# A change to a kernel

A Trainium2 kernel in raw Bass. Each change is traced through the code before it is run; then its result is given, and at the end why.

## The inputs

From the reference program:

~~~python
D_MODEL = 1024
BATCH = 1
SEQ = 512
DEPTH = 1
CHUNK = 64
D_MIX = D_MODEL
SSD_HEADS = 8
SSD_HEAD_DIM = 64
SSD_INNER = SSD_HEADS * SSD_HEAD_DIM
SSD_GROUPS = 2
SSD_STATE = 128
CONV_WIDTH = 4
SSD_CONV_DIM = SSD_INNER + 2 * SSD_GROUPS * SSD_STATE
ATT_HEADS = 8
ATT_HEAD_DIM = 64
ATT_INNER = ATT_HEADS * ATT_HEAD_DIM
Q_BLOCK = 128
N_EXPERT_GROUPS = 4
EXPERTS_PER_GROUP = 4
N_EXPERTS = N_EXPERT_GROUPS * EXPERTS_PER_GROUP
TOP_K = 2
D_FF_EXPERT = 512
DEEPNORM_ALPHA = (2.0 * DEPTH) ** 0.25
DEEPNORM_BETA = (8.0 * DEPTH) ** -0.25
LN_EPS = 1e-5
RMS_EPS = 1e-5
IN_SIZES = (SSD_INNER, SSD_CONV_DIM, SSD_HEADS, ATT_INNER, ATT_INNER, ATT_INNER, ATT_HEADS)
D_IN_PROJ = SSD_INNER + SSD_CONV_DIM + SSD_HEADS + 3 * ATT_INNER + ATT_HEADS
DEPTH_2 = 2
N_MIXERS = 2
N_ATTN_LAYERS = (DEPTH_2 + 1) // 2
N_RWKV_LAYERS = DEPTH_2 // 2
DA_HEADS = 8
DA_HEAD_DIM = D_MODEL // (2 * DA_HEADS)
DA_QBLOCK = 128
RW_HEAD = 64
RW_HEADS = D_MODEL // RW_HEAD
RW_GN_EPS = 64e-5
def setup_inputs(seed=0):
    out = dict(first_inputs(seed))
    for name, value in second_inputs(seed + 1).items():
        if name != "x":
            out[name + "_2"] = value
    return out
def setup_inputs(seed=0):
    import zlib
    import numpy as np
    out = dict(_drawn_inputs(seed))
    spreads = {}
    factors = {'conv_b': 3.993,
     'router_group_b': 5.462,
     'router_expert_b': 5.397,
     'attn_subln_g_2': 6.278,
     'rw_w1_2': 8.0,
     'rw_w2_2': 8.0,
     'rw_a0_2': 5.613,
     'rw_k_k_2': 8.0,
     'rw_k_a_2': 8.0,
     'rw_lnx_g_2': 22.646,
     'rw_lnx_b_2': 23.475,
     'moe_rg_b_2': 6.131,
     'moe_re_b_2': 6.286}
    for name, (base, spread) in spreads.items():
        noise = np.random.default_rng([zlib.crc32(name.encode()), seed]).standard_normal(out[name].shape)
        drawn = base * np.exp(spread * noise) if base else spread * noise
        out[name] = __import__('jax').numpy.asarray(drawn.astype(out[name].dtype))
    for name, factor in factors.items():
        out[name] = (out[name] * factor).astype(out[name].dtype)
    return out
~~~

## The kernel

This version passes the check below. Parts that the changes do not touch are left out, as marked.

~~~python
from contextlib import ExitStack
import numpy as np
import concourse.bass as bass
from concourse import mybir
F32 = mybir.dt.float32
I32 = mybir.dt.int32
U32 = mybir.dt.uint32
ALU = mybir.AluOpType
ACT = mybir.ActivationFunctionType
AX = mybir.AxisListType.X
P = 128
T = 512
D = 1024
NT = T // P
NK = D // P
CH = 512
SLOTS = 6
# ... lines 18 to 21 left out
HEADS = 8
HD = 64
# ... lines 24 to 30 left out
SCALE = HD ** -0.5
LAMBDA_INIT = 0.8 - 0.6
DA_HEADS = 8
RC = 64
NC_R = T // RC
# ... lines 36 to 39 left out
    def __init__(self, sem):
        self.sem = sem
        self.total = 0
    def take(self, n):
        base = self.total
# ... lines 45 to 47 left out
    def __init__(self, eng, steps):
        self.eng, self.steps = eng, steps
# ... lines 50 to 53 left out
def build(nc, a, out, stop=None):
    ctx = ExitStack()
    with ctx:
        def sb(name, cols, dt=F32):
            return ctx.enter_context(nc.sbuf_tensor(name, [P, cols], dt))
        def signal(name):
            return Signal(ctx.enter_context(nc.semaphore(name)))
        ring = sb("ring", SLOTS * NK * CH)
        x_tok = sb("x_tok", NT * D)[:, :].rearrange("p (j d) -> p j d", j=NT)
        xt_mem = sb("xt_mem", NK * T)
        xT = xt_mem[:, :].rearrange("p (k t) -> p k t", k=NK)
        arena = sb("arena", 16448)
# ... lines 66 to 68 left out
        ps = ctx.enter_context(nc.psum_tensor("ps", [P, 8, 512], F32))
# ... lines 70 to 72 left out
        ident, mask_qk, mask_sq, before, ones, low_ts, low_st, upto_st = (const(n) for n in range(8))
# ... lines 74 to 78 left out
        def view(mem, at, *shape):
            n = int(np.prod(shape))
            v = mem[:, at:at + n]
            if len(shape) == 2:
                return v.rearrange("p (a b) -> p a b", a=shape[0])
            if len(shape) == 3:
                return v.rearrange("p (a b c) -> p a b c", a=shape[0], b=shape[1])
            return v
        def slot(n):
            return ring[:, n * NK * CH:(n + 1) * NK * CH]
# ... lines 89 to 92 left out
        consts = signal("consts_ready")
# ... lines 94 to 99 left out
        pool_chain = signal("pool_chain")
        ln_done = signal("ln_done")
        stat = signal("variance_ready")
        sq = signal("deviation_ready")
# ... lines 104 to 120 left out
        mixer_at, moe_at = [], []
# ... lines 122 to 147 left out
        def stream_mixer(sp, first, last):
            for n in range(first, last):
                if n - SLOTS in used:
                    sp.wait_ge(*used[n - SLOTS])
                if stream[n] is not None:
                    load_chunk(sp, n)
                else:
                    l = max(i for i in range(3) if moe_at[i] <= n)
                    load_expert_chunk(sp, l, (n - moe_at[l]) // 3, (n - moe_at[l]) % 3, n)
# ... lines 157 to 175 left out
        mean_var = view(small, 0, 32)
# ... lines 177 to 401 left out
        CB_AT = (0, 512, 896, 1152)
# ... lines 403 to 572 left out
        def attention_stage(n_comp, q, k, v, dv_head, put, lam=None, forget=False):
# ... lines 574 to 583 left out
            with nc.Block() as block:
                @block.tensor
                def _(pe):
                    def scores(n):
                        h, j = n // NT, n % NT
                        for c in range(n_comp):
# ... lines 590 to 592 left out
                            for lo, hi in ((j * P, (j + 1) * P), (0, j * P))[0:1 + (j > 0)]:
                                part = score(n, c)[:, lo:hi]
# ... lines 595 to 601 left out
                    def turn(n):
                        pe.wait_ge(dve_b.sem, n0 + n + 1)
                        if n >= 2:
                            pe.wait_ge(act_b.sem, c0 + n - 1)
                        for i in range(n % NT + 1):
                            ins = pe.transpose(ps[:, 4 + n % 2, i * P:(i + 1) * P],
                                               prob[n % 2][0][:, i * P:(i + 1) * P], ident)
                        ins.then_inc(tr.sem, 1)
# ... lines 610 to 627 left out
                def _(act):
                    for s in range(jobs + 2):
                        if s < jobs:
                            for c in range(n_comp):
# ... lines 632 to 634 left out
                                act.activation(prob[s % 2][c][:, 0:width(s)], score(s, c), ACT.Exp,
                                               bias=st[:, s % 2, 2 + c:3 + c], scale=SCALE,
# ... lines 637 to 673 left out
        def moe_stage(l, alpha, g_src, b_src, last):
            E, EPG = n_experts[l], n_experts[l] // 4
            G = 4
# ... lines 677 to 680 left out
            at = [400]
# ... lines 682 to 688 left out
            first, pick_g = take(NT), take(NT, G)
# ... lines 690 to 805 left out
            s_hit, s_got, s_rows, s_turned, s_xg, s_gu, s_silu, s_h, s_hturned, s_hT, s_down, s_y, s_stored, s_slots = (
                signal(f"{n}{l}").sem for n in (
# ... lines 808 to 810 left out
            c0 = moe_at[l]
# ... lines 812 to 817 left out
            with nc.Block() as block:
                @block.sync
                def _(sp):
                    with sp.Fori(0, pairs - 1) as i:
                        for e in range(2):
                            end = value(sp, bass.ds(2 * i + e + 1, 1))
                            sp.wait_ge(s_down, end)
                            for j in range(3):
                                load_expert_chunk(sp, l, 2 * i + 2 + e, j, c0 + 3 * e + j)
                    if l < 2:
                        for e in range(2):
                            sp.wait_ge(s_down, value(sp, slice(E - 1 + e, E + e)))
# ... lines 830 to 832 left out
                def _(pe):
# ... lines 834 to 848 left out
                    with pe.Fori(0, pairs) as i:
                        for e in range(2):
# ... lines 851 to 855 left out
                            start, end = value(pe, bass.ds(2 * i + e, 1), 0), value(pe, bass.ds(2 * i + e + 1, 1))
                            with pe.Fori(start, end) as g:
                                for n in range(first_chunk, first_chunk + 3):
                                    pe.wait_ge(arrived[n % SLOTS].sem, i * 16 + 16 * (n // SLOTS + 1))
# ... lines 860 to 868 left out
                                pe.transpose(ps[:, 3, 0:P], hidden, ident).then_inc(s_hturned, 1)
# ... lines 870 to 879 left out
                def _(act):
                    def take_rows():
                        act.activation(x_rows, ps[:, 0, 0:W].rearrange("p (h c) -> p h c", h=2), ACT.Copy).then_inc(s_rows, 1)
# ... lines 883 to 896 left out
                def _(dve):
                    def select(g):
# ... lines 899 to 901 left out
                        dve.tensor_tensor(hit, hit1, hit2, ALU.add).then_inc(s_hit, 1)
                        dve.tensor_scalar(slots_now, slots_now, float(BLK), None, ALU.subtract).then_inc(s_slots, 1)
# ... lines 904 to 907 left out
                    dve.memset(mean_var[:, 5:6], 0.0).then_inc(s_y, 1)
# ... lines 909 to 948 left out
        q2 = view(arena, 0, DA_HEADS, T)
# ... lines 950 to 955 left out
        def qkv_stage():
            first = mixer_at[1]
            m0, e0, l0 = mm.take(24), ev.take(24), loaded.take(32)
            for c in range(6):
                used[first + c] = (mm.sem, m0 + 4 * (c + 1))
# ... lines 961 to 963 left out
            with nc.Block() as block:
# ... lines 965 to 972 left out
                def _(pe):
                    for n in range(24):
# ... lines 975 to 977 left out
                        if j == 0:
                            wait_chunk(pe, first + c)
# ... lines 980 to 990 left out
                def _(act):
                    act.wait_ge(dve_a.sem, x0 + 1)
                    act.activation(sums, sums, ACT.Exp).then_inc(act_a.sem, 1)
                    for n in range(24):
                        c, j = n // 4, n % 4
                        act.wait_ge(mm.sem, m0 + n + 1)
                        dst = (q2, k2)[c // 2][:, 4 * (c % 2) + j, :] if c < 4 else v2[:, j, (c - 4) * CH:(c - 3) * CH]
                        act.activation(dst, ps[:, n % 8, :], ACT.Copy).then_inc(ev.sem, 1)
                @block.vector
                def _(dve):
# ... lines 1001 to 1003 left out
                    dve.tensor_reduce(sums, prods, AX, ALU.add).then_inc(dve_a.sem, 1)
# ... lines 1005 to 1007 left out
        def subln_stage():
            squares = view(xt_mem, 0, NT, D)
# ... lines 1010 to 1012 left out
            with nc.Block() as block:
                @block.scalar
                def _(act):
                    act.wait_ge(dve_a.sem, x0 + 1)
                    act.activation(ms, ms, ACT.Sqrt).then_inc(act_a.sem, 1)
                @block.vector
                def _(dve):
# ... lines 1020 to 1023 left out
                    dve.tensor_scalar(ms, ms, 1.0 / P, RMS_EPS, ALU.mult, ALU.add).then_inc(dve_a.sem, 1)
# ... lines 1025 to 1029 left out
        rT = view(arena, 0, NK, T)
        k3 = view(arena, NK * T, NK, T)
        v3 = view(arena, 2 * NK * T, NT, D)
        w2a2 = rows[:, 0:D]
        h_wa = rows[:, D:D + T]
        h_g = rows[:, D + T:D + 2 * T]
        h_g2 = small[0:GATE_LORA - P, 40:40 + T]
        N_PAR = 5
        K_K, K_A, R_K, W0, A0 = range(N_PAR)
        par = view(small, 552, N_PAR, NK)
        same_head = small[:, 592:720]
        def rkv_stage():
            first = mixer_at[2]
            mixes = {"w": 3, "a": 4, "g": 5, "r": 0, "k": 1, "v": 2}
            xx = view(arena, 3 * NK * T, NK, T)
            buf = {"w": view(arena, 2 * NK * T, NK, T), "a": k3}
# ... lines 1046 to 1050 left out
            jobs = ["w", "a", "g", "g2"] + [(n, c, j) for n in "rkv" for c in range(2) for j in range(4)]
            m0, e0, l0 = mm.take(28), ev.take(28), loaded.take(16 * 16)
            x0, c0 = dve_a.take(6), consts.take(1)
            for c in range(6):
                used[first + c] = (mm.sem, m0 + 4 + 4 * (c + 1))
# ... lines 1056 to 1062 stand in the diff
                        pool.dma_start(dst, src).then_inc(loaded.sem, 16)
                    with nc.allow_non_contiguous_dma("parameter columns"):
                        for n in range(6):
                            load(mu[:, n, :], a["rw_mu_2"][0][n].rearrange("(k p) -> p k", p=P))
# ... lines 1067 to 1069 left out
                        load(w2a2[0:64, :], a["rw_w2_2"][0])
                        load(w2a2[64:128, :], a["rw_a2_2"][0])
                        for n, src in ((K_K, "rw_k_k_2"), (K_A, "rw_k_a_2"), (W0, "rw_w0_2"), (A0, "rw_a0_2")):
                            load(par[:, n, :], a[src][0].rearrange("(k p) -> p k", p=P))
                        load(par[:, R_K, :], a["rw_r_k_2"][0].rearrange("h n -> (h n)").rearrange("(k p) -> p k", p=P))
                    link = Chain(pool, pool_chain)
                    link(pool.memset(same_head, 0.0))
                    pool.memset(same_head[0:HD, 0:HD], 1.0)
                    pool.memset(same_head[HD:P, HD:P], 1.0).then_inc(consts.sem, 1)
# ... lines 1079 to 1092 left out
                def _(pe):
                    pe.wait_ge(loaded.sem, l0 + 16 * 16)
                    order = list(mixes)
                    for n, job in enumerate(jobs):
                        if n >= 8:
                            pe.wait_ge(ev.sem, e0 + n - 7)
                        bank = ps[:, n % 8, :]
# ... lines 1100 to 1107 left out
                        else:
# ... lines 1109 to 1113 left out
                            for k in range(NK):
# ... lines 1115 to 1117 left out
                                else:
                                    ins = pe.matmul(bank, w[:, k, j * P:(j + 1) * P], xm[:, k, :],
# ... lines 1120 to 1122 left out
                def _(act):
                    for n, job in enumerate(jobs):
                        act.wait_ge(mm.sem, m0 + n + 1)
                        bank = ps[:, n % 8, :]
                        if n < 4:
                            dst, src, f = ((h_wa[0:64, :], bank[0:64, :], ACT.Tanh), (h_wa[64:128, :], bank[64:128, :], ACT.Copy),
                                           (h_g, bank, ACT.Sigmoid), (h_g2, bank[0:GATE_LORA - P, :], ACT.Sigmoid))[n]
                        else:
                            name, c, j = job
                            src, f = bank, ACT.Copy
# ... lines 1133 to 1260 stand in the diff
                        for u in range(8):
                            ins = pe.matmul(ps[:, 5 + u // 4, (u % 4) * P:(u % 4 + 1) * P], AKM[:, u, 0:P], QC[:, u, :],
                                            start=True, stop=True)
                        ins.then_inc(E["z"], 1)
                        pe.wait_ge(E["zc"], i + 1)
                        for u in range(8):
                            ins = pe.matmul(ps[:, 1 + u // 4, (u % 4) * P:(u % 4 + 1) * P], TT[:, u, :], Z[:, u, :],
# ... lines 1268 to 1394 stand in the diff
                        dve.memset(S[:, 0, :], 0.0).then_inc(E["mnc"], 1)
                        for c in range(1, NC_R):
# ... lines 1397 to 1410 stand in the diff
            by_tile = "p (c j v) -> p c j v"
            yc = arena[:, 0:NK * T].rearrange(by_tile, c=NK, j=NT)
            tmp = arena[:, NK * T:2 * NK * T].rearrange("p (n v) -> p n v", v=HD)
            tmp_c = arena[:, NK * T:2 * NK * T].rearrange(by_tile, c=NK, j=NT)
            g2a, g2b, ln_g, ln_b = (view(arena, 3 * NK * T + n * D, D) for n in range(4))
            bonus_all = view(rows, 128, NK, NT, 2)
            mean, var = view(rows, 0, 64), view(rows, 64, 64)
            l0, x0, a0, m0 = loaded.take(64), dve_a.take(1), act_a.take(1), mm.take(2 * NT)
            def by_channel(row):
                return row.rearrange("p (c v) -> p c v", c=NK).unsqueeze(2).to_broadcast([P, NK, NT, P])
# ... lines 1421 to 1427 stand in the diff
                                     (ln_g, a["rw_lnx_g_2"][0].partition_broadcast(P)),
                                     (ln_b, a["rw_lnx_b_2"][0].partition_broadcast(P))):
                        pool.dma_start(dst, src).then_inc(loaded.sem, 16)
                @block.tensor
# ... lines 1432 to 1439 left out
                def _(act):
                    act.wait_ge(dve_a.sem, x0 + 1)
                    act.activation(var, var, ACT.Sqrt, bias=eps_gn).then_inc(act_a.sem, 1)
# ... lines 1443 to 1470 left out
        def store_stage():
            o0 = stored.take(16)
            with nc.Block() as block:
                @block.sync
                def _(sp):
                    sp.dma_start(out[0].rearrange("(j p) d -> p j d", p=P), x_tok).then_inc(stored.sem, 16)
                    sp.wait_ge(stored.sem, o0 + 16)
# ... lines 1478 to 1540 left out
~~~

## The check

Each version is built for the chip and then run in the instruction-level simulator with its race detector on. The run must end, and the outputs must be finite and agree with the reference within bounds. A version can fail by a data race, a semaphore race, a deadlock, NaN or inf, wrong values, a read of memory that it has not written, or a refusal by the build. The simulator fills memory that was never written with NaN and refuses most reads of bytes that still belong to an earlier tile. The race detector takes semaphore waits and drains, with what follows from them, as order. Queue order serves between TensorE's matmuls and transposes, except in the row-tile case below; on another engine it does not order a compute instruction's write after an earlier compute instruction's read, whatever the distance. It also counts as data races, when nothing orders them, two engines on one PSUM bank and 32-partition quadrant, reads included; two matmuls from different row tiles of one tiling mode into one bank and quadrant; and two Pool instructions in which different Q7 cores both read or both write the same 16 partitions, the cores being counted from each operand's start partition. A wait on an engine's compute instruction covers its earlier compute instructions. Most reads of SBUF or PSUM bytes last written under another tensor's name are refused, padding included.

## Change 1, to the kernel above

~~~diff
--- before.py
+++ after.py
@@ -1056,7 +1056,7 @@
             with nc.Block() as block:
                 @block.sync
                 def _(sp):
-                    stream_mixer(sp, first + SLOTS, first + 11)
+                    stream_mixer(sp, first + SLOTS, first + 8)
                 @block.gpsimd
                 def _(pool):
                     def load(dst, src):
@@ -1133,128 +1133,148 @@
                             dst = v3[:, j, c * CH:(c + 1) * CH] if name == "v" else (rT if name == "r" else k3)[:, 4 * c + j, :]
                         act.activation(dst, src, f).then_inc(ev.sem, 1)
         def wkv_stage():
-            s = [view(arena, 3 * NK * T + n * T, T) for n in range(8)] + [view(xt_mem, n * T, T) for n in range(8)]
-            keep, logd, cum, decay, inv, before_d, lr, kk = s[0:8]
+            first = mixer_at[2]
+            mem = [slot((first + 2 + n) % SLOTS) for n in range(4)]
+            logd, lr, cum, before_d, inv, decay, kk, norm = (view(mem[0], n * T, T) for n in range(8))
+            XX = view(mem[1], 0, 8, 2 * P)
+            TT = view(mem[1], 16 * P, 8, P)
+            QC = view(mem[1], 24 * P, 8, P)
+            Z = view(mem[2], 0, 8, P)
+            MT = view(mem[2], 8 * P, NC_R, P)
+            NN = view(mem[2], 16 * P, NC_R, HD)
+            S = view(mem[2], 20 * P, NC_R, HD)
+            Y0 = view(mem[2], 24 * P, NT, 2, HD)
+            AKM = view(mem[3], 0, 8, 4 * P)
+            spare = 3 * NK * T
+            keep, rkr, RQ = (view(arena, spare + n * T, T) for n in range(3))
+            RH = view(arena, spare + 3 * T, 8, P)
+            lora2 = view(arena, spare + 5 * T, 2, P)
             tile4 = "p (j t) -> p j t"
             AR = view(xt_mem, 0, NT, 2, P)
             A_T, R_T = AR[:, :, 0, :], AR[:, :, 1, :]
-            B_T, K_T = s[10], s[11]
-            A_tok, B_tok, K_tok, V = (s[n].rearrange("p (j c) -> p j c", j=NT) for n in (12, 13, 14, 15))
-            XX = view(arena, 3 * NK * T + T, 8, 2 * P)
-            S = s[5].rearrange("p (c i) -> p c i", c=NC_R)
-            TT = view(arena, 3 * NK * T + 6 * T, 8, P)
-            Z = view(arena, 3 * NK * T + T, 8, P)
-            QC = view(xt_mem, 2 * T, 8, P)
-            LKV = view(arena, 3 * NK * T + 4 * T, 8, HD)
-            Y0 = view(arena, 3 * NK * T + T, NT, 2, HD)
-            MT = view(arena, 3 * NK * T + 6 * T, NC_R, P)
+            B_T, K_T = view(xt_mem, 2 * T, T), view(xt_mem, 3 * T, T)
+            B_tok, K_tok, V = (view(xt_mem, n * T, NT, P) for n in (4, 5, 6))
             low_st_d = mask_sq
-            NN = view(arena, 3 * NK * T + 3 * T, NC_R, HD)
-            AKM = slot((mixer_at[2] + 11) % SLOTS).rearrange("p (u c) -> p u c", u=8)
-            w2a2_now = AKM[:, 0, 0:P]
             masks = cst[:, 6 * P:8 * P]
             pcol = cols[:, 16:16 + N_PAR]
             p_end = cols[:, 24:24 + NC_R]
+            strip = slice(3 * P, 4 * P)
             units = [(e, j) for e in range(2) for j in range(NT)]
             ROUNDS = RB.bit_length() - 2
             assert RC == 2 * RB
-            names = ("lora2", "lora", "par", "sig", "sq", "shift", "ssq", "exp", "ops", "turned", "tok", "val", "low", "lowm",
-                     "lkv", "lkvc", "q", "c", "qc", "z", "zc", "q2", "q2c", "mt0", "r2", "r2c", "y0", "y0c", "mn", "mnc", "yy", "yc")
+            names = ("lora2", "first_lora", "lora", "par", "sig", "sq", "shift", "first_sums", "ssq", "exp", "ops", "turned", "tok", "val", "low", "lowm",
+                     "lkv", "lkvc", "q", "qc", "z", "zc", "q2", "q2c", "r2", "r2c", "y0", "y0c", "mn", "mnc", "yy", "yc")
             E = {n: signal(f"wkv_{n}").sem for n in names}
-            p_akm, d_akm, p_sq, a_sq, p_tt, d_tt = (signal(f"wkv_{n}").sem for n in (
-                "products", "masked", "squared", "squares_taken", "t_products", "t_added"))
+            p_akm, d_low, d_akm, p_sq, a_sq, p_tt, d_tt = (signal(f"wkv_{n}").sem for n in (
+                "products", "low_masked", "masked", "squared", "squares_taken", "t_products", "t_added"))
             p_s, d_s = signal("wkv_state_product").sem, signal("wkv_state").sem
-            chain_v, d_low = signal("wkv_dve_chain").sem, signal("wkv_low_masked").sem
+            chain_v = signal("wkv_dve_chain").sem
+            PREPARE_LINKS, TURN_LINKS = 11, 13
             class LoopChain:
-                def __init__(self, eng, sem, turn, n):
-                    self.eng, self.sem, self.turn, self.n, self.at = eng, sem, turn, n, 0
+                def __init__(self, eng, sem, base, turn, n):
+                    self.eng, self.sem, self.base, self.turn, self.n, self.at = eng, sem, base, turn, n, 0
                 def __call__(self, ins):
                     self.at += 1
                     ins.then_inc(self.sem, 1)
-                    self.eng.wait_ge(self.sem, self.turn * self.n + self.at)
-                def end(self):
-                    assert self.at == self.n, self.at
+                    self.eng.wait_ge(self.sem, self.turn * self.n + self.base + self.at)
             def rows_of(e):
                 return slice(e * HD, (e + 1) * HD)
+            def tile_of(mem3, n):
+                return mem3[:, bass.ds(n, 1), :].rearrange("p o t -> p (o t)")
+            def turns(eng, turn):
+                with eng.Fori(0, NK - 1) as i:
+                    turn(i, True)
+                turn(NK - 1, False)
             with nc.Block() as block:
                 @block.gpsimd
                 def _(pool):
+                    def take_lora2(n):
+                        for e in range(2):
+                            ins = pool.tensor_tensor(lora2[:, e, :], w2a2[:, bass.ds(n * P, P)],
+                                                     same_head[:, e * HD:e * HD + 1].to_broadcast([P, P]), ALU.mult)
+                        ins.then_inc(E["lora2"], 1)
+                    def turn(i, more):
+                        if more:
+                            pool.wait_ge(E["lora"], i + 1)
+                            take_lora2(i + 1)
+                        for u in range(8):
+                            pool.wait_ge(d_low, i * 8 + u + 1)
+                            pool.tensor_tensor(AKM[:, u, 0:P], AKM[:, u, 0:P], XX[:, u, P:2 * P], ALU.subtract)
+                            pool.tensor_tensor(TT[:, u, :], XX[:, u, P:2 * P], ident, ALU.add).then_inc(d_akm, 1)
+                        pool.wait_ge(E["yc"], i + 1)
+                        pool.tensor_copy(V, v3[:, :, bass.ds(i * P, P)]).then_inc(E["val"], 1)
                     link = Chain(pool, pool_chain)
                     link(pool.memset(keep, 1.0))
                     link(pool.memset(keep.rearrange("p (c t) -> p c t", c=NC_R)[:, :, 0:1], 0.0))
+                    link(pool.memset(MT, 0.0))
                     link(pool.tensor_copy(low_st_d, low_st))
                     for r in range(P // RB - 1):
                         link(pool.memset(low_st_d[r * RB:(r + 1) * RB, (r + 1) * RB:P], 0.0))
                     pool.tensor_copy(cols[:, 32:33], one_col).then_inc(consts.sem, 1)
-                    with pool.Fori(0, NK) as i:
-                        pool.wait_ge(E["yc"], i + 1)
-                        pool.tensor_copy(w2a2_now, w2a2[:, bass.ds(i * P, P)]).then_inc(E["lora2"], 1)
-                        pool.tensor_copy(V, v3[:, :, bass.ds(i * P, P)]).then_inc(E["val"], 1)
-                        pool.wait_ge(E["q2"], i + 1)
-                        for e in range(2):
-                            off = slice((1 - e) * HD, (2 - e) * HD)
-                            zero = low_st[rows_of(e), off].unsqueeze(1).to_broadcast([HD, NC_R, HD])
-                            ins = pool.tensor_tensor(MT[rows_of(e), :, off], zero, zero, ALU.add)
-                        ins.then_inc(E["mt0"], 1)
+                    take_lora2(0)
+                    turns(pool, turn)
                 @block.tensor
                 def _(pe):
-                    with pe.Fori(0, NK) as i:
-                        pe.wait_ge(E["yc"], i + 1)
-                        pe.wait_ge(E["lora2"], i + 1)
-                        for e in range(2):
-                            ins = pe.matmul(ps[:, e, :], w2a2_now[rows_of(e), :], h_wa[rows_of(e), :],
-                                            start=True, stop=True)
-                        ins.then_inc(E["lora"], 1)
-                        pe.wait_ge(E["sq"], i + 1)
-                        pe.matmul(ps[:, 2, :], same_head, kk, start=True, stop=True).then_inc(E["ssq"], 1)
+                    def lora(u):
+                        return pe.matmul(ps[:, u, strip], lora2[:, u // NT, :], h_wa[:, u % NT * P:(u % NT + 1) * P],
+                                         start=True, stop=True)
+                    def head_sums(j):
+                        return pe.matmul(ps[:, j, strip], same_head, norm[:, j * P:(j + 1) * P], start=True, stop=True)
+                    def turn(i, more):
                         pe.wait_ge(E["ops"], i + 1)
                         for n, src in enumerate((A_T, B_T.rearrange(tile4, j=NT), K_T.rearrange(tile4, j=NT))):
                             for j in range(NT):
-                                pe.transpose(ps[:, 3 + n, j * P:(j + 1) * P], src[:, j, :], ident)
+                                pe.transpose(ps[:, n, j * P:(j + 1) * P], src[:, j, :], ident)
                         for j in range(NT):
-                            ins = pe.matmul(ps[:, 6, 2 * j:2 * j + 2], decay[:, j * P:(j + 1) * P], same_head[:, 0:P:HD],
+                            ins = pe.matmul(ps[:, 3, 2 * j:2 * j + 2], rkr[:, j * P:(j + 1) * P], same_head[:, 0:P:HD],
                                             start=True, stop=True)
                         ins.then_inc(E["turned"], 1)
                         for u, (e, j) in enumerate(units):
-                            ins = pe.matmul(ps[:, e, j * P:(j + 1) * P], A_T[rows_of(e), j, :],
+                            ins = pe.matmul(ps[:, 4 + e, j * P:(j + 1) * P], A_T[rows_of(e), j, :],
                                             B_T[rows_of(e), j * P:(j + 1) * P], start=True, stop=True)
                         ins.then_inc(E["low"], 1)
                         for u, (e, j) in enumerate(units):
-                            bank = (u + 2) % 8
-                            if u == 1:
+                            if u == 0:
                                 pe.wait_ge(E["tok"], i + 1)
+                            if u == 4:
+                                pe.wait_ge(E["lowm"], i + 1)
                             if u == 6:
-                                pe.wait_ge(E["lowm"], i + 1)
+                                pe.wait_ge(E["yc"], i + 1)
                             for n, src in enumerate((B_T, K_T)):
-                                ins = pe.matmul(ps[:, bank, 2 * n * P:2 * (n + 1) * P], src[rows_of(e), j * P:(j + 1) * P],
+                                ins = pe.matmul(ps[:, u, 2 * n * P:2 * (n + 1) * P], src[rows_of(e), j * P:(j + 1) * P],
                                                 AR[rows_of(e), j, :, :], start=True, stop=True)
                             ins.then_inc(p_akm, 1)
                         for r in range(ROUNDS):
                             for u in range(8):
                                 if r == 0:
-                                    pe.wait_ge(d_akm, i * 8 + min(u + 7, 8))
+                                    pe.wait_ge(d_akm, i * 8 + u + 1)
                                 else:
                                     pe.wait_ge(a_sq, i * 8 * ROUNDS + 8 * (r - 1) + u + 1)
                                     pe.wait_ge(d_tt, i * 8 * ROUNDS + 8 * (r - 1) + u + 1)
                                 x, xt = XX[:, u, 0:P], XX[:, u, P:2 * P]
                                 pe.matmul(ps[:, u, 0:P], xt, x, start=True, stop=True)
                                 pe.matmul(ps[:, u, P:2 * P], x, xt, start=True, stop=True).then_inc(p_sq, 1)
+                            if more and r == 0:
+                                pe.wait_ge(E["lora2"], i + 2)
+                            if more and r == 1:
+                                pe.wait_ge(E["sq"], i + 2)
                             for u in range(8):
                                 pe.wait_ge(a_sq, i * 8 * ROUNDS + 8 * r + u + 1)
-                                pe.matmul(ps[:, u, 2 * P:3 * P], XX[:, u, 0:P], TT[:, u, :], start=True, stop=True)\
-                                  .then_inc(p_tt, 1)
+                                ins = pe.matmul(ps[:, u, 2 * P:3 * P], XX[:, u, 0:P], TT[:, u, :], start=True, stop=True)
+                                if more and r == 0:
+                                    ins = lora(u)
+                                if more and r == 1 and u < NT:
+                                    ins = head_sums(u)
+                                ins.then_inc(p_tt, 1)
                         pe.wait_ge(d_tt, (i + 1) * (8 * ROUNDS))
                         pe.wait_ge(E["val"], i + 1)
                         for u, (e, j) in enumerate(units):
                             ins = pe.matmul(ps[:, 0, u * HD:(u + 1) * HD], AKM[:, u, 2 * P:3 * P], V[:, j, rows_of(e)],
                                             start=True, stop=True)
                         ins.then_inc(E["lkv"], 1)
-                        for u, (e, j) in enumerate(units):
-                            ins = pe.matmul(ps[:, 1 + u // 4, (u % 4) * P:(u % 4) * P + HD], TT[:, u, :], A_tok[:, j, rows_of(e)],
-                                            start=True, stop=True)
                         pe.wait_ge(E["lkvc"], i + 1)
-                        for u, (e, j) in enumerate(units):
-                            ins = pe.matmul(ps[:, 1 + u // 4, (u % 4) * P + HD:(u % 4 + 1) * P], TT[:, u, :], LKV[:, u, :],
+                        for u in range(8):
+                            ins = pe.matmul(ps[:, 1 + u // 4, (u % 4) * P:(u % 4 + 1) * P], TT[:, u, :], RH[:, u, :],
                                             start=True, stop=True)
                         ins.then_inc(E["q"], 1)
                         pe.wait_ge(E["qc"], i + 1)
@@ -1268,127 +1288,166 @@
                                             start=True, stop=True)
                         ins.then_inc(E["q2"], 1)
                         pe.wait_ge(E["q2c"], i + 1)
-                        for u, (e, j) in enumerate(units):
-                            ins = pe.matmul(ps[rows_of(e), 3, j * P:(j + 1) * P], QC[:, u, 0:HD], AKM[:, u, P:2 * P],
-                                            start=True, stop=True)
-                        ins.then_inc(E["r2"], 1)
                         for half in range(2):
                             hs = rows_of(half)
                             for u, (e, j) in enumerate(units):
                                 at = slice(j * HD, (j + 1) * HD)
                                 m, n = ps[rows_of(e), 5 + half, at], ps[rows_of(e), 7 * (1 - half), at]
-                                pe.matmul(m, ident[hs, hs], ident[hs, hs], start=True, stop=False)
-                                pe.matmul(m, QC[hs, u, 0:HD], B_tok[hs, j, rows_of(e)], start=False, stop=True)
+                                pe.matmul(m, QC[hs, u, 0:HD], B_tok[hs, j, rows_of(e)], start=True, stop=True)
                                 pe.matmul(n, B_tok[hs, j, rows_of(e)], QC[hs, u, HD:P], start=True, stop=False)
                                 ins = pe.matmul(n, K_tok[hs, j, rows_of(e)], V[hs, j, rows_of(e)], start=False, stop=True)
                         ins.then_inc(E["mn"], 1)
                         for u, (e, j) in enumerate(units):
+                            ins = pe.matmul(ps[rows_of(e), 3, j * P:(j + 1) * P], QC[:, u, 0:HD], AKM[:, u, P:2 * P],
+                                            start=True, stop=True)
+                        ins.then_inc(E["r2"], 1)
+                        pe.wait_ge(E["mnc"], i + 1)
+                        for c in range(1, NC_R + 1):
+                            if 2 <= c < NC_R:
+                                pe.wait_ge(d_s, i * (NC_R - 1) + c - 1)
+                            if c < NC_R:
+                                pe.matmul(ps[:, 1, c * HD:(c + 1) * HD], MT[:, c - 1, :], S[:, c - 1, :],
+                                          start=True, stop=True).then_inc(p_s, 1)
+                            e, j = units[c - 1]
                             o = ps[:, 4, (2 * j + e) * HD:(2 * j + e + 1) * HD]
-                            pe.matmul(o, AKM[:, u, P:2 * P], QC[:, u, HD:P], start=True, stop=False)
-                            ins = pe.matmul(o, AKM[:, u, 3 * P:4 * P], V[:, j, rows_of(e)], start=False, stop=True)
+                            pe.matmul(o, AKM[:, c - 1, P:2 * P], QC[:, c - 1, HD:P], start=True, stop=False)
+                            ins = pe.matmul(o, AKM[:, c - 1, 3 * P:4 * P], V[:, j, rows_of(e)], start=False, stop=True)
                         ins.then_inc(E["y0"], 1)
-                        pe.wait_ge(E["mnc"], i + 1)
-                        for c in range(1, NC_R):
-                            if c >= 2:
-                                pe.wait_ge(d_s, i * (NC_R - 1) + c - 1)
-                            pe.matmul(ps[:, 1, c * HD:(c + 1) * HD], MT[:, c - 1, :], S[:, c - 1, :],
-                                      start=True, stop=True).then_inc(p_s, 1)
                         pe.wait_ge(E["r2c"], i + 1)
                         pe.wait_ge(E["y0c"], i + 1)
                         pe.wait_ge(d_s, (i + 1) * (NC_R - 1))
                         for e, j in units:
-                            ins = pe.matmul(ps[:, 3 + e, j * P:(j + 1) * P], R_T[rows_of(e), j, :],
+                            ins = pe.matmul(ps[:, 6 + e, j * P:(j + 1) * P], RQ[rows_of(e), j * P:(j + 1) * P],
                                             S[rows_of(e), 2 * j:2 * j + 2, :], start=True, stop=True)
                         ins.then_inc(E["yy"], 1)
+                    pe.wait_ge(E["lora2"], 1)
+                    for u in range(8):
+                        ins = lora(u)
+                    ins.then_inc(E["first_lora"], 1)
+                    pe.wait_ge(E["sq"], 1)
+                    pe.wait_ge(E["lora"], 1)
+                    for j in range(NT):
+                        ins = head_sums(j)
+                    ins.then_inc(E["first_sums"], 1)
+                    turns(pe, turn)
                 @block.scalar
                 def _(act):
-                    with act.Fori(0, NK) as i:
-                        act.wait_ge(E["lora"], i + 1)
-                        act.wait_ge(E["par"], i + 1)
-                        act.activation(logd, ps[:, 0, :], ACT.Sigmoid, bias=pcol[:, W0:W0 + 1])
-                        act.activation(lr, ps[:, 1, :], ACT.Sigmoid, bias=pcol[:, A0:A0 + 1]).then_inc(E["sig"], 1)
-                        act.wait_ge(E["shift"], i + 1)
+                    def sigmoids(n):
+                        act.wait_ge(E["lora"], n + 1)
+                        act.wait_ge(E["par"], n + 1)
+                        act.activation(logd, logd, ACT.Sigmoid, bias=pcol[:, W0:W0 + 1])
+                        act.activation(lr, lr, ACT.Sigmoid, bias=pcol[:, A0:A0 + 1]).then_inc(E["sig"], 1)
+                    def exponentials(n):
+                        act.wait_ge(E["shift"], n + 1)
                         act.activation(decay, cum, ACT.Exp)
                         act.activation(inv, cum, ACT.Exp, scale=-1.0)
                         act.activation(before_d, before_d, ACT.Exp)
-                        act.wait_ge(E["ssq"], i + 1)
-                        act.activation(B_T, ps[:, 2, :], ACT.Sqrt).then_inc(E["exp"], 1)
+                        act.wait_ge(E["ssq"], n + 1)
+                        act.activation(norm, B_T, ACT.Sqrt).then_inc(E["exp"], 1)
+                    def turn(i, more):
                         act.wait_ge(E["turned"], i + 1)
-                        for n, dst in enumerate((A_tok, B_tok, K_tok)):
-                            act.activation(dst, ps[:, 3 + n, :].rearrange(tile4, j=NT), ACT.Copy)
-                        act.activation(k3[:, bass.ds(i, 1), 0:2 * NT], ps[:, 6, 0:2 * NT].unsqueeze(1), ACT.Copy).then_inc(E["tok"], 1)
+                        act.activation(RH.rearrange("p (e j) c -> p j e c", e=2)[:, :, :, 0:HD],
+                                       ps[:, 0, :].rearrange("p (j e c) -> p j e c", j=NT, e=2), ACT.Copy)
+                        for n, dst in enumerate((B_tok, K_tok)):
+                            act.activation(dst, ps[:, 1 + n, :].rearrange(tile4, j=NT), ACT.Copy)
+                        act.activation(k3[:, bass.ds(i, 1), 0:2 * NT], ps[:, 3, 0:2 * NT].unsqueeze(1), ACT.Copy).then_inc(E["tok"], 1)
+                        act.wait_ge(E["yc"], i + 1)
+                        act.activation(RQ.rearrange(tile4, j=NT), R_T, ACT.Copy)
                         for r in range(ROUNDS):
                             for u in range(8):
                                 act.wait_ge(p_sq, i * 8 * ROUNDS + 8 * r + u + 1)
                                 act.activation(XX[:, u, :], ps[:, u, 0:2 * P], ACT.Copy).then_inc(a_sq, 1)
+                            if more and r == 0:
+                                sigmoids(i + 1)
+                            if more and r == 1:
+                                exponentials(i + 1)
                         act.wait_ge(E["lkv"], i + 1)
-                        act.activation(LKV, ps[:, 0, :].rearrange("p (u c) -> p u c", u=8), ACT.Copy).then_inc(E["lkvc"], 1)
+                        act.activation(RH[:, :, HD:P], ps[:, 0, :].rearrange("p (u c) -> p u c", u=8), ACT.Copy).then_inc(E["lkvc"], 1)
                         act.wait_ge(E["q"], i + 1)
                         act.activation(QC, ps[:, 1:3, :].rearrange("p b (u c) -> p (b u) c", u=4), ACT.Copy).then_inc(E["qc"], 1)
                         act.wait_ge(E["z"], i + 1)
                         act.activation(Z, ps[:, 5:7, :].rearrange("p b (u c) -> p (b u) c", u=4), ACT.Copy).then_inc(E["zc"], 1)
                         act.wait_ge(E["y0"], i + 1)
                         act.activation(Y0, ps[:, 4, :].rearrange("p (j e c) -> p j e c", j=NT, e=2), ACT.Copy).then_inc(E["y0c"], 1)
+                    sigmoids(0)
+                    exponentials(0)
+                    turns(act, turn)
                 @block.vector
                 def _(dve):
                     c0 = consts.total + 1
-                    dve.memset(mean_var[:, 5:6], 0.0).then_inc(E["yc"], 1)
-                    with dve.Fori(0, NK) as i:
-                        link = LoopChain(dve, chain_v, i, 13)
-                        r_now, k_now = rT[:, bass.ds(i, 1), :].rearrange("p o t -> p (o t)"), k3[:, bass.ds(i, 1), :].rearrange("p o t -> p (o t)")
-                        dve.tensor_copy(pcol, par[:, :, bass.ds(i, 1)].rearrange("p n o -> p (n o)")).then_inc(E["par"], 1)
-                        dve.wait_ge(E["par"], i + 1)
-                        link(dve.tensor_scalar(B_T, k_now, pcol[:, K_K:K_K + 1], None, ALU.mult))
-                        dve.tensor_tensor(kk, B_T, B_T, ALU.mult).then_inc(E["sq"], 1)
-                        dve.wait_ge(E["sig"], i + 1)
-                        dve.wait_ge(consts.sem, c0)
+                    def take_lora(u):
+                        return dve.tensor_copy((logd, lr)[u // NT][:, u % NT * P:(u % NT + 1) * P], ps[:, u, strip])
+                    def take_sums(j):
+                        return dve.tensor_copy(B_T[:, j * P:(j + 1) * P], ps[:, j, strip])
+                    def squares(n, link):
+                        dve.tensor_copy(pcol, par[:, :, bass.ds(n, 1)].rearrange("p n o -> p (n o)")).then_inc(E["par"], 1)
+                        dve.wait_ge(E["par"], n + 1)
+                        link(dve.tensor_scalar(kk, tile_of(k3, n), pcol[:, K_K:K_K + 1], None, ALU.mult))
+                        dve.tensor_tensor(norm, kk, kk, ALU.mult).then_inc(E["sq"], 1)
+                    def log_decays(n, link):
+                        dve.wait_ge(E["sig"], n + 1)
                         link(dve.tensor_scalar(logd, logd, -float(np.exp(-0.5)), None, ALU.mult))
                         link(dve.tensor_tensor_scan(cum, keep, logd, 0.0, ALU.mult, ALU.add))
                         dve.tensor_tensor(before_d, cum, logd, ALU.subtract).then_inc(E["shift"], 1)
                         link(dve.tensor_scalar(K_T, lr, 1.0, pcol[:, K_A:K_A + 1], ALU.subtract, ALU.mult))
-                        link(dve.scalar_tensor_tensor(K_T, K_T, 1.0, k_now, ALU.add, ALU.mult))
-                        dve.wait_ge(E["exp"], i + 1)
-                        link(dve.tensor_scalar(B_T, B_T, 1e-12, None, ALU.max))
-                        link(dve.reciprocal(B_T, B_T))
-                        link(dve.tensor_scalar(kk, k_now, pcol[:, K_K:K_K + 1], None, ALU.mult))
-                        link(dve.tensor_tensor(kk, kk, B_T, ALU.mult))
+                        link(dve.scalar_tensor_tensor(K_T, K_T, 1.0, tile_of(k3, n), ALU.add, ALU.mult))
+                    def unit_kk(n, link):
+                        dve.wait_ge(E["exp"], n + 1)
+                        link(dve.tensor_scalar(norm, norm, 1e-12, None, ALU.max))
+                        link(dve.reciprocal(norm, norm))
+                        link(dve.tensor_tensor(kk, kk, norm, ALU.mult))
+                    def operands(n, link):
                         dve.scalar_tensor_tensor(A_T, kk.rearrange(tile4, j=NT), -1.0, before_d.rearrange(tile4, j=NT), ALU.mult, ALU.mult)
                         link(dve.tensor_tensor(B_T, kk, lr, ALU.mult))
                         dve.tensor_tensor(B_T, B_T, inv, ALU.mult)
-                        dve.tensor_tensor(R_T, r_now.rearrange(tile4, j=NT), decay.rearrange(tile4, j=NT), ALU.mult)
+                        dve.tensor_tensor(R_T, tile_of(rT, n).rearrange(tile4, j=NT), decay.rearrange(tile4, j=NT), ALU.mult)
+                        link(dve.scalar_tensor_tensor(rkr, tile_of(rT, n), pcol[:, R_K:R_K + 1], K_T, ALU.mult, ALU.mult))
+                        link(dve.tensor_tensor(K_T, K_T, inv, ALU.mult))
+                        dve.memset(mean_var[:, 5:6], 0.0).then_inc(E["ops"], 1)
+                    def turn(i, more):
+                        link = LoopChain(dve, chain_v, PREPARE_LINKS, i, TURN_LINKS)
                         link(dve.tensor_copy(p_end, decay[:, RC - 1::RC]))
-                        link(dve.scalar_tensor_tensor(decay, r_now, pcol[:, R_K:R_K + 1], K_T, ALU.mult, ALU.mult))
-                        dve.tensor_tensor(K_T, K_T, inv, ALU.mult).then_inc(E["ops"], 1)
                         dve.wait_ge(E["low"], i + 1)
-                        dve.wait_ge(E["turned"], i + 1)
-                        dve.tensor_tensor(XX[:, :, 0:P], ps[:, 0:2, :].rearrange("p b (u c) -> p (b u) c", u=4),
+                        dve.tensor_tensor(XX[:, :, 0:P], ps[:, 4:6, :].rearrange("p b (u c) -> p (b u) c", u=4),
                                           low_ts.unsqueeze(1).to_broadcast([P, 8, P]), ALU.mult).then_inc(E["lowm"], 1)
                         for u in range(8):
                             dve.wait_ge(p_akm, i * 8 + u + 1)
-                            bank = ps[:, (u + 2) % 8, :]
-                            dve.tensor_tensor(XX[:, u, P:2 * P], bank[:, 0:P], low_st_d, ALU.mult)
+                            dve.tensor_tensor(XX[:, u, P:2 * P], ps[:, u, 0:P], low_st_d, ALU.mult)
                             dve.tensor_tensor(AKM[:, u, :].rearrange("p (a c) -> p a c", a=2),
-                                              bank.rearrange("p (a c) -> p a c", a=2),
+                                              ps[:, u, :].rearrange("p (a c) -> p a c", a=2),
                                               masks.unsqueeze(1).to_broadcast([P, 2, 2 * P]), ALU.mult).then_inc(d_low, 1)
-                            dve.wait_ge(d_low, i * 8 + u + 1)
-                            dve.tensor_tensor(AKM[:, u, 0:P], AKM[:, u, 0:P], XX[:, u, P:2 * P], ALU.subtract)
-                            dve.tensor_tensor(TT[:, u, :], XX[:, u, P:2 * P], ident, ALU.add).then_inc(d_akm, 1)
+                        if more:
+                            squares(i + 1, link)
                         for r in range(ROUNDS):
                             for u in range(8):
                                 dve.wait_ge(p_tt, i * 8 * ROUNDS + 8 * r + u + 1)
-                                dve.tensor_tensor(TT[:, u, :], TT[:, u, :], ps[:, u, 2 * P:3 * P], ALU.add).then_inc(d_tt, 1)
+                                ins = dve.tensor_tensor(TT[:, u, :], TT[:, u, :], ps[:, u, 2 * P:3 * P], ALU.add)
+                                if more and r == 0:
+                                    ins = take_lora(u)
+                                if more and r == 1 and u < NT:
+                                    ins = take_sums(u)
+                                ins.then_inc(d_tt, 1)
+                            if more and r == 0:
+                                dve.memset(mean_var[:, 5:6], 0.0).then_inc(E["lora"], 1)
+                            if more and r == 1:
+                                dve.memset(mean_var[:, 5:6], 0.0).then_inc(E["ssq"], 1)
+                            if more and r == 0:
+                                log_decays(i + 1, link)
+                            if more and r == 1:
+                                unit_kk(i + 1, link)
+                            if more and r == 2:
+                                dve.wait_ge(E["tok"], i + 1)
+                                operands(i + 1, link)
                         dve.wait_ge(E["q2"], i + 1)
                         dve.tensor_tensor(QC, QC, ps[:, 1:3, :].rearrange("p b (u c) -> p (b u) c", u=4), ALU.add).then_inc(E["q2c"], 1)
-                        dve.wait_ge(E["r2"], i + 1)
-                        dve.tensor_tensor(R_T, R_T, ps[:, 3, :].rearrange(tile4, j=NT), ALU.add).then_inc(E["r2c"], 1)
                         dve.wait_ge(E["mn"], i + 1)
                         pe2 = p_end.rearrange("p (j h) -> p j h", h=2)
-                        dve.wait_ge(E["mt0"], i + 1)
                         mt, nn = (m.rearrange("p (j h) i -> p j h i", h=2) for m in (MT, NN))
                         for half in range(2):
                             for e in range(2):
-                                dve.tensor_copy(mt[rows_of(e), :, half, e * HD:(e + 1) * HD],
-                                                ps[rows_of(e), 5 + half, 0:NT * HD].rearrange("p (j i) -> p j i", j=NT))
+                                dve.tensor_tensor(mt[rows_of(e), :, half, e * HD:(e + 1) * HD],
+                                                  ps[rows_of(e), 5 + half, 0:NT * HD].rearrange("p (j i) -> p j i", j=NT),
+                                                  ident[rows_of(e), rows_of(e)].unsqueeze(1).to_broadcast([HD, NT, HD]), ALU.add)
                             ins = dve.tensor_tensor(nn[:, :, half, :], ps[:, 7 * (1 - half), 0:NT * HD].rearrange("p (j i) -> p j i", j=NT),
                                                     pe2[:, :, half].unsqueeze(2).to_broadcast([P, NT, HD]), ALU.mult)
                         link(ins)
@@ -1397,14 +1456,34 @@
                             dve.wait_ge(p_s, i * (NC_R - 1) + c)
                             dve.scalar_tensor_tensor(S[:, c, :], ps[:, 1, c * HD:(c + 1) * HD], p_end[:, c - 1:c],
                                                      NN[:, c - 1, :], ALU.mult, ALU.add).then_inc(d_s, 1)
+                            if c == 1:
+                                dve.wait_ge(E["r2"], i + 1)
+                                dve.tensor_tensor(RQ, RQ, ps[:, 3, :], ALU.add).then_inc(E["r2c"], 1)
+                        dve.wait_ge(E["y0c"], i + 1)
                         dve.wait_ge(E["yy"], i + 1)
                         for e in range(2):
                             for h in range(2):
-                                ins = dve.tensor_tensor(r_now[rows_of(h), :].rearrange("p (j e v) -> p j e v", j=NT, e=2)[:, :, e, :],
-                                                        ps[rows_of(h), 3 + e, :].rearrange("p (j v) -> p j v", j=NT)[:, :, rows_of(h)],
+                                ins = dve.tensor_tensor(tile_of(rT, i)[rows_of(h), :].rearrange("p (j e v) -> p j e v", j=NT, e=2)[:, :, e, :],
+                                                        ps[rows_of(h), 6 + e, :].rearrange("p (j v) -> p j v", j=NT)[:, :, rows_of(h)],
                                                         Y0[rows_of(h), :, e, :], ALU.add)
                         ins.then_inc(E["yc"], 1)
-                        link.end()
+                    dve.memset(mean_var[:, 5:6], 0.0).then_inc(E["yc"], 1)
+                    dve.wait_ge(consts.sem, c0)
+                    link = LoopChain(dve, chain_v, 0, 0, 0)
+                    squares(0, link)
+                    dve.wait_ge(E["first_lora"], 1)
+                    for u in range(8):
+                        ins = take_lora(u)
+                    ins.then_inc(E["lora"], 1)
+                    log_decays(0, link)
+                    dve.wait_ge(E["first_sums"], 1)
+                    for j in range(NT):
+                        ins = take_sums(j)
+                    ins.then_inc(E["ssq"], 1)
+                    unit_kk(0, link)
+                    operands(0, link)
+                    assert link.at == PREPARE_LINKS, link.at
+                    turns(dve, turn)
             consts.take(1)
         def wkv_out_stage():
             y = arena[:, 0:NK * T].rearrange("p (n v) -> p n v", v=HD)
@@ -1421,7 +1500,7 @@
             with nc.Block() as block:
                 @block.sync
                 def _(sp):
-                    stream_mixer(sp, mixer_at[2] + 11, mixer_at[2] + 12)
+                    stream_mixer(sp, mixer_at[2] + 8, mixer_at[2] + 12)
                 @block.gpsimd
                 def _(pool):
                     for dst, src in ((g2a, a["rw_g2_2"][0][0:P]), (g2b[0:GATE_LORA - P, :], a["rw_g2_2"][0][P:GATE_LORA]),
~~~

### Trace

1. Hunks in order.
 - rkv sync: streams chunks first+6..first+7 only (was to first+10).
 - wkv buffers: logd, lr, cum, before_d, inv, decay, kk, norm, XX, TT, QC, Z, MT, NN, S, Y0 and AKM move to four ring slots; keep, rkr, RQ, RH, lora2 sit in the arena tail; AR, B_T, K_T, B_tok, K_tok, V sit in xt_mem.
 - Semaphores: "c" and "mt0" leave, "first_lora" and "first_sums" arrive.
 - Pool: take_lora2, the AKM subtraction and the TT start; MT is zeroed once.
 - PE: lora and head_sums for turn i+1 go to columns 384:512 of banks; r2, mn, y0 and state products are reordered; yy moves to banks 6 and 7.
 - ACT and DVE: preparation of turn i+1 runs before and inside rounds 0, 1, 2 of turn i; RQ replaces R_T at the end; ident is added by DVE.
 - wkv_out: streams first+8..first+11.

2. Extents. A slot is NK*CH = 4096 columns = 32P. mem[0] is 8*512 = 4096. mem[1] is 16P+8P+8P = 32P. mem[2] ends at 24P+4P = 28P. mem[3] is 8*4P = 32P. Arena: spare = 12288; keep, rkr, RQ to 13824, RH to 14848, lora2 at 12288+2560 = 14848 to 15104, below 16448. xt_mem: AR 0..1024, B_T, K_T to 2048, then B_tok, K_tok, V to 3584 of 4096. No overlap.

3. Does a weight load land on these slots? Chunks first+6 and first+7 use the slots of first and first+1; mem uses those of first+2..first+5. The latter are reloaded only in wkv_out's block, as chunk first+11 already was over AKM; `used[first + c]` covers c = 2..5. Their rkv matmuls belong to the preceding block.

4. Link counts. squares has 1, log_decays 4, unit_kk 3, operands 3: total 11 = PREPARE_LINKS. A full turn adds p_end and `link(ins)`: 13. The first link of turn 0 waits for 12, of turn 6 for 6*13+12 = 90, of turn 7 for 103. After turn 6 the count is 11+91 = 102, so all agree. RB is 32 by the assert, so ROUNDS = 4 and r == 2 exists.

5. lora path. Pool's `take_lora2(0)` makes lora2 = 1; turn i makes i+2, and PE waits `E["lora2"], i + 2`. Pool's overwrite waits `E["lora"], i + 1`, which DVE raises after copying the previous strips, hence after PE read lora2. Values: same_head column 0 or 64 masks w2a2 to rows of e, so a K=128 product with h_wa equals the old K=64 one; h_wa rows 0:64 and 64:128 were both written in rkv.

6. PSUM in the rounds. Does a strip write meet a reader? Round r writes bank u columns 256:384 after `a_sq`, then lora(u) in the same bank, and the increment of p_tt sits on the last of them; MATMULs complete in order by the Trainium skill's TensorE page. DVE adds TT, copies the strip, then raises d_tt; the next squares in bank u wait for that d_tt. In round 1 u<4 carries head_sums, u≥4 increments on the TT product. Closed. In round 0 squares wait `d_akm` for u, raised by Pool after `d_low`, so DVE has left bank u.

7. Bank reuse at the turn's edge. PE enters turn i+1 without waiting for yc. Banks 0-3: bank 0 was read before mnc, bank 1 by d_s, bank 2 by q2c, bank 3 by r2c, all waited. Banks 4 and 5: y0c, and mn's reads before mnc. DVE may still read 6 and 7 for yy; the products u = 6, 7 wait `E["yc"], i + 1`, where the initial memset gives 1 and each turn adds one. u = 0 waits tok (ACT has left banks 0-3), u = 4 waits lowm. Closed.

8. Row tiles. low: bank 4+e. Products: one e per bank. Bank 4 goes from e=0 in low to e=1 at u=4, with lowm between. mn: banks 5 and 7 take half 0, 6 and 0 take half 1, one row tile each. yy: bank 6 e=0 follows half 1, bank 7 e=1 follows half 0; DVE's reads and the d_s waits stand between. n's start and accumulate are adjacent; a later start=True clears only bits of finished groups. y0's pairs are adjacent in bank 4, while states go to bank 1.

9. Early overwrites of turn i's operands.
 - K_T in round 0 and B_T (take_sums) in round 1: PE's last reads are the products, and DVE has waited all eight p_akm.
 - R_T and A_T in round 2: ACT's `act.activation(RQ..., R_T, ACT.Copy)` precedes its a_sq, and DVE's p_tt wait follows those through PE.
 - decay by ACT in round 1: p_end was copied from it behind a link, before shift.
 - rkr in round 2: turned is implied by `E["tok"]`.
 - pcol: rkr's read is linked; ACT's bias reads end at sig.
 - norm: PE's read ends before ssq, ACT writes after ssq.
 - cum: ACT's reads end at exp, waited in unit_kk.

10. DVE against itself, since queue order does not protect a write after a read. K_T *= inv follows the linked rkr. before_d's rewrite follows A_T's read with later links between. The rT output follows reads linked in operands. NN, p_end and S are rewritten after `E["yy"]`, which follows d_s. The mean_var memsets are separated by links or the sig and exp waits. Closed.

11. RQ, RH, Y0, V. ACT rewrites RQ after yc, so PE's yy read is over. RH is rewritten after turned of the next turn, behind q on PE. Y0 is rewritten after y0, which is behind PE's yc wait. V is rewritten after yc, and PE waits val before lkv. RH's halves are A_tok in (e j) order and LKV, both filled before q.

12. MT. Pool zeroes it once before consts; DVE waits `consts.sem, c0` before anything, and DVE fills only diagonal blocks, so off-diagonals remain zero in a private region. The added identity block starts on the same partition as the PSUM input and output: one PSUM input, legal on DVE. It equals the removed ident product.

13. Pool hazards. Its loop operands all start at partition 0, so core and partitions match; the low_st_d memsets starting elsewhere are each linked. It touches no PSUM. DVE's later reads of TT come through d_akm, then p_tt.

14. Deadlock. Round 0: ACT finishes eight a_sq before waiting lora; DVE raises lora from p_tt, which need only those a_sq and lora2; Pool's lora2 needs the earlier lora. sig then frees DVE. Round 1: sq was raised before the rounds; ssq, then exp, follow. Round 2: operands needs tok, early in the turn. State: c=1 needs mnc; DVE's r2 wait is met, as PE raised r2 before mnc. The last turn omits both sides of every prepared wait. In the prelude, sq precedes first_lora, and lora precedes head_sums. No cycle.

15. Correction to step 9: A_T also feeds the transposes and low as lhsT; both precede the products on PE, so the same waits close it. The riskiest access is R_T's overwrite in round 2 while turn i still needs it, closed by the RQ copy ahead of a_sq. No fault was found; the forecast is a pass, with the residual risk in left-out lines and builder checks.

Verdict before the run: it passes the check (chance of passing: 82 in 100).

### Result

The version passed the check.

## Why change 1 passed

A near version failed with a data race:

~~~text
RaceCondition: Serialization hazard (Pool instruction with Q7 core 4 reading SBUF partitions 64-79 then Pool instruction with Q7 core 0 reading SBUF partitions 64-79): the earlier instruction is Pool instruction #123 and engine Pool is only synchronized with Pool instructions through #122 when the current instruction issues; two Q7 cores both reading, or both writing, the same 16 SBUF partitions at the same time can corrupt data and hang the Pool engine (seen on trn2 hardware). Make the Pool engine wait for the earlier instruction's completion before it issues the current one.
Earlier instruction:
[cut]
~~~

From that version to this one (the hunks that bear on the fault; 9 others are left out):

~~~diff
--- before.py
+++ after.py
@@ -1190,6 +1190,8 @@
                 def _(pool):
                     def take_lora2(n):
-                        pool.tensor_copy(lora2[0:HD, 0, :], w2a2[0:HD, bass.ds(n * P, P)])
-                        pool.tensor_copy(lora2[HD:P, 1, :], w2a2[HD:P, bass.ds(n * P, P)]).then_inc(E["lora2"], 1)
+                        for e in range(2):
+                            ins = pool.tensor_tensor(lora2[:, e, :], w2a2[:, bass.ds(n * P, P)],
+                                                     same_head[:, e * HD:e * HD + 1].to_broadcast([P, P]), ALU.mult)
+                        ins.then_inc(E["lora2"], 1)
                     def turn(i, more):
                         if more:
@@ -1205,5 +1207,4 @@
                     link(pool.memset(keep, 1.0))
                     link(pool.memset(keep.rearrange("p (c t) -> p c t", c=NC_R)[:, :, 0:1], 0.0))
-                    link(pool.memset(lora2, 0.0))
                     link(pool.memset(MT, 0.0))
                     link(pool.tensor_copy(low_st_d, low_st))
~~~

The near version broke in Pool's `take_lora2`. The rule, from the message and the check, is that two unsynchronised Pool instructions must not make different Q7 cores both read, or both write, the same 16 partitions, with cores counted from each operand's start partition.

The near version copied `lora2[HD:P, 1, :]` from `w2a2[HD:P, ...]`. That operand starts at partition 64, so core 0 reads 64-79, as the message says. Pool instruction #123 is likely `pool.tensor_copy(cols[:, 32:33], one_col).then_inc(consts.sem, 1)`. It stands outside `link(...)` just before `take_lora2(0)` and covers 128 partitions from 0, so its core 4 reads 64-79. The lower-half copy uses only cores 0-3 and cannot be that partner.

Here `pool.tensor_tensor(lora2[:, e, :], w2a2[:, bass.ds(n * P, P)], ...)` starts at partition 0, as do `AKM[:, u, 0:P]`, `TT[:, u, :]` and `V`, so each core keeps its own partitions. The column `same_head[:, e * HD:e * HD + 1]` zeroes the other 64 rows, which also replaces the dropped `link(pool.memset(lora2, 0.0))`. The low_st_d memsets, most of which start above 0, are each linked.

The nine other hunks between the two versions are not printed, so nothing is concluded from them.

The trace in hindsight. The forecast was right. Step 13 decided it: "Its loop operands all start at partition 0, so core and partitions match". It did not single out `take_lora2`, and step 15 ranked the R_T overwrite as riskier. A false step: step 12, "DVE waits `consts.sem, c0` before anything"; `dve.memset(mean_var[:, 5:6], 0.0).then_inc(E["yc"], 1)` comes first, which does not touch MT, so the conclusion stands. Step 1 is also wrong to list AKM among the buffers that move: `(mixer_at[2] + 11) % SLOTS` and `(first + 5) % SLOTS` are the same slot, as step 3 implies, and nothing rests on it. Recounted and right: 11 and 13 links, waits 12, 90 and 103, ROUNDS = 4, arena end 15104. The pass settles the left-out lines and the builder's acceptance for this check, not the chip.

To carry over. When a change adds Pool work on part of the partitions, count the Q7 cores from each operand's start partition and check that every earlier Pool instruction not covered by a wait or a drain gives the same core to the same 16 partitions, for reads as well as writes.
